# A change to a kernel

A Trainium2 kernel in Tile. Each change is traced through the code before it is run; then its result is given, and at the end why.

## The inputs

From the reference program:

~~~python
D_MODEL = 1024
BATCH = 1
SEQ = 1024
DEPTH = 1
CHUNK = 64
Q_BLOCK = 128
NORM_EPS = 1e-6
MLA_HEADS = 8
MLA_Q_RANK = 384
MLA_KV_RANK = 256
MLA_NOPE = 64
MLA_ROPE = 32
MLA_QK_DIM = MLA_NOPE + MLA_ROPE
MLA_V = 64
ROPE_THETA = 10000.0
FOX_HEADS = 8
FOX_HEAD_DIM = 64
FOX_WIDTH = FOX_HEADS * FOX_HEAD_DIM
SSM_HEADS = 16
SSM_HEAD_DIM = 64
SSM_INNER = SSM_HEADS * SSM_HEAD_DIM
SSM_GROUPS = 2
SSM_STATE = 128
SSM_CONV = 4
SSM_XBC = SSM_INNER + 2 * SSM_GROUPS * SSM_STATE
D_FF = 2816
FFN_CONV = 3
N_BRANCH = 3
MLA_OUT = MLA_HEADS * MLA_V
MLA_IN = MLA_Q_RANK + MLA_KV_RANK + MLA_ROPE
FOX_IN = 3 * FOX_WIDTH + FOX_HEADS
SSM_IN = SSM_INNER + SSM_XBC + SSM_HEADS
GATE_IN = N_BRANCH * D_MODEL
D_IN = MLA_IN + FOX_IN + SSM_IN + GATE_IN
kernel_name = "hybrid_mla_fox_ssd_gated_block"
~~~

The reference program's inputs, by name, type and shape:

~~~text
x: float32 [1, 1024, 1024]
positions: int32 [1, 1024]
norm_mix_g: float32 [1, 1024]
w_in: float32 [1, 1024, 7864]
b_gate: float32 [1, 3072]
mla_q_norm_g: float32 [1, 384]
mla_w_uq: float32 [1, 384, 768]
mla_kv_norm_g: float32 [1, 256]
mla_w_ukv: float32 [1, 256, 1024]
mla_q_gain: float32 [1, 96]
mla_k_gain: float32 [1, 96]
fox_q_gain: float32 [1, 64]
fox_k_gain: float32 [1, 64]
fox_b_f: float32 [1, 8]
ssm_conv_w: float32 [1, 4, 1536]
ssm_conv_b: float32 [1, 1536]
ssm_dt_bias: float32 [1, 16]
ssm_A_log: float32 [1, 16]
ssm_D: float32 [1, 16]
ssm_norm_g: float32 [1, 1024]
w_br_mla: float32 [1, 512, 1024]
w_br_fox: float32 [1, 512, 1024]
w_br_ssm: float32 [1, 1024, 1024]
w_out: float32 [1, 1024, 1024]
norm_ffn_g: float32 [1, 1024]
ffn_w_up: float32 [1, 1024, 5632]
ffn_conv_w: float32 [1, 3, 5632]
ffn_conv_b: float32 [1, 5632]
ffn_w_down: float32 [1, 2816, 1024]
~~~

## The kernel

This version passes the check below. Parts that the changes do not touch are left out, as marked.

~~~python
import math
from contextlib import ExitStack
import numpy as np
import concourse.bass as bass
import concourse.tile as tile
from concourse import mybir
from concourse.masks import make_identity
from concourse._compat import with_exitstack
F32 = mybir.dt.float32
F32R = mybir.dt.float32r
BF16 = mybir.dt.bfloat16
I32 = mybir.dt.int32
# ... lines 13 to 15 left out
PSUM = bass.MemoryType.PSUM
DRAM = bass.MemoryType.DRAM
P = 128
D = 1024
S = 1024
NT = S // P
# ... lines 22 to 33 left out
def block_kernel(ctx: ExitStack, tc: tile.TileContext, x, positions, norm_mix_g, w_in, b_gate,
# ... lines 35 to 39 left out
    V, A, G, T, SY = nc.vector, nc.scalar, nc.gpsimd, nc.tensor, nc.sync
# ... lines 41 to 50 left out
    keep = ("ident", "pc_f1", "pc_f2", "pc_n")
# ... lines 52 to 72 left out
    ident = const([P, P], F32, "ident")
    make_identity(nc, ident)
    cp2.tile([P, 8], F32, name="lead2", tag="lead2")
    identb = const([P, P], BF16, "identb")
    G.tensor_copy(identb, ident)
# ... lines 78 to 80 left out
    G.affine_select(out=tri, in_=ones, compare_op=ALU.is_ge, fill=0.0, base=0,
                    pattern=[[1, P]], channel_multiplier=-1)
    strict = const([P, P], F32, "strict")
    G.affine_select(out=strict, in_=ones, compare_op=ALU.is_gt, fill=0.0, base=0,
                    pattern=[[-1, P]], channel_multiplier=1)
    mssd = const([P, 4, P], BF16, "mssd")
    G.memset(mssd, 0.0)
    G.affine_select(out=mssd, in_=mssd, compare_op=ALU.is_ge, fill=NEG, base=0,
                    pattern=[[0, 4], [1, P]], channel_multiplier=-1)
    mfox = const([P, P], BF16, "mfox")
    G.memset(mfox, 0.0)
    G.affine_select(out=mfox, in_=mfox, compare_op=ALU.is_ge, fill=NEG, base=0,
                    pattern=[[-1, P]], channel_multiplier=1)
# ... lines 94 to 109 left out
    def uid(s):
        cnt[0] += 1
        return f"{s}_{cnt[0]}"
    def split(h, l, src, he=None, le=None):
        he = he or A
        le = le or V
        i = A.activation(h, src, AF.Copy) if he is A else he.tensor_copy(h, src)
        return i, le.tensor_sub(l, src, f32(h))
    def rsqrt(pool, y, v, n):
        yi = pool.tile([P, n], I32, name=uid("rs_i"), tag="rs_i")
        V.tensor_single_scalar(yi, v.bitcast(I32), 1, op=ALU.logical_shift_right)
# ... lines 121 to 142 left out
    def norm_tile(pool, tag, spool, psp, xt, gbc, h, l, t, ptag):
# ... lines 144 to 149 left out
        A.activation(xn, xt, AF.Square, accum_out=ss)
# ... lines 151 to 154 left out
        if wide:
            A.activation(xn, xg, AF.Copy, scale=r)
# ... lines 157 to 159 left out
        for g in range(2):
            pt = psp.tile([P, 4, P], F32, name=uid("pt"), tag=ptag, bufs=2)
            for j in range(4):
                k = 4 * g + j
                T.transpose(pt[:, j, :], xn[:, k * P:(k + 1) * P], ident)
            hs = h[half][:, 4 * g:4 * g + 4, c0:c0 + P]
            ls = l[half][:, 4 * g:4 * g + 4, c0:c0 + P]
            A.activation(hs, pt, AF.Copy)
# ... lines 168 to 175 left out
    psp = pjp.enter_context(TP("psb", 1, space=PSUM))
    def acc(name="acc", tag="mm"):
        return psp.tile([P, 512], F32, name=uid(name), tag=tag, bufs=4 if tag == "mm" else 2)
    def tps(shape=None):
        return psp.tile(shape or [P, 4, P], F32, name=uid("tp"), tag="tp", bufs=2)
    def rope_and_columns(rp):
# ... lines 182 to 202 left out
        G.tensor_mul(ang, pos_f.unsqueeze(2).to_broadcast([P, NT, 16]),
                     invt.unsqueeze(1).to_broadcast([P, NT, 16]))
# ... lines 205 to 234 left out
        V.scalar_tensor_tensor(out=ra, in0=rc, scalar=-1.0, in1=rc, op0=ALU.mult, op1=ALU.max)
# ... lines 236 to 238 left out
        A.activation(cos, ra, AF.Sin, bias=hpi, scale=-1.0)
# ... lines 240 to 243 left out
        pt = psp.tile([P, 84], F32, name="pcp", tag="tp", bufs=2)
        T.transpose(pt, pr, ident[0:84, 0:84])
        A.activation(pc_g, pt, AF.Copy, scale=0.5)
        for dst, srcs in ((pc_f1, (ffn_conv_w[:, 0, :], ffn_conv_w[:, 1, :])),
# ... lines 248 to 251 left out
            pt = psp.tile([P, 88], F32, name=uid("pcp"), tag="tp", bufs=2)
            T.transpose(pt, pr, ident[0:88, 0:88])
            A.activation(dst, pt, AF.Copy)
        pr = rp.tile([NK, P], F32, name="pr_n", tag="prn", bufs=1)
        SY.dma_start(pr, ssm_norm_g.rearrange("o (r p) -> (o r) p", p=P))
        pt = psp.tile([P, NK], F32, name="pcn", tag="tp", bufs=2)
        T.transpose(pt, pr, ident[0:NK, 0:NK])
        A.activation(pc_n, pt, AF.Copy)
# ... lines 260 to 277 left out
    with ExitStack() as p0:
# ... lines 279 to 283 left out
        def wsplit(pool, tag, shape, pieces):
            h = pool.tile(shape, F32R, name=tag + "h", tag=tag + "h", bufs=1)
            l = pool.tile(shape, F32R, name=tag + "l", tag=tag + "l", bufs=1)
            for k, c0, c1, srcs in pieces:
# ... lines 288 to 290 left out
                split(h[:, k, c0:c1], l[:, k, c0:c1], raw[:, 0:c1 - c0])
            return h, l
        def load_x(t):
            xt = ap_.tile([P, D], F32, name=uid("xt"), tag="xt", bufs=3)
            SY.dma_start(xt, x[0, t * P:(t + 1) * P, :])
            xts.append(xt)
        load_x(0)
        gmix = bcast(norm_mix_g[0], D, "gmix", ap_)
        norm_tile(ap_, "xn", mp, psp, xts[0], gmix, hnh, hnl, 0, "tp")
# ... lines 300 to 309 left out
        norm_tile(ap_, "xn", mp, psp, xts[1], gmix, hnh, hnl, 1, "tp")
        for t in range(NT):
            if t + 3 < NT:
                load_x(t + 3)
            if t + 2 < NT:
                norm_tile(ap_, "xn", mp, psp, xts[t + 2], gmix, hnh, hnl, t + 2, "tp")
# ... lines 316 to 327 left out
            A.activation(krs[:, t, :], p2[:, 256:288], AF.Copy)
            A.activation(small[:, t, :], p2[:, 288:312], AF.Copy)
# ... lines 330 to 339 left out
            for k0, k1 in ((0, 3), (3, 5)):
                pt = tps()
                for k in range(k0, k1):
                    T.transpose(pt[:, k - k0, :], cn[:, k * P:(k + 1) * P], ident)
                A.activation(ch[t][:, k0:k1, :], pt[:, 0:k1 - k0, :], AF.Copy)
# ... lines 345 to 353 left out
    def load_cols(pool, tag, c0, n, bufs):
        h = pool.tile([P, NK, n], F32R, name=uid(tag), tag=tag + "h", bufs=bufs)
        l = pool.tile([P, NK, n], F32R, name=uid(tag), tag=tag + "l", bufs=bufs)
        for k in range(0, NK, 2):
            raw = pool.tile([P, 2, n], F32, name=uid("raw"), tag=tag + "r", bufs=2)
            SY.dma_start(raw, w_inv[:, k:k + 2, c0:c0 + n])
            split(h[:, k:k + 2, :], l[:, k:k + 2, :], raw)
        return h, l
    with ExitStack() as pm:
# ... lines 363 to 368 left out
        def rope(eng, dst, src, t, n):
            c = cos[:, t:t + 1, :].to_broadcast([P, n, 16])
            s = sin[:, t:t + 1, :].to_broadcast([P, n, 16])
# ... lines 372 to 383 left out
        for t in range(NT):
# ... lines 385 to 387 left out
            for i in range(2):
# ... lines 389 to 392 left out
                A.activation(qn[:, 4 * i:4 * i + 4, :], p[:, :384].rearrange("p (h d) -> p h d", d=96), AF.Copy)
            for i in range(2):
# ... lines 395 to 400 left out
                A.activation(kv[:, hs, :], pv_[:, :, 0:64], AF.Copy)
                split(vv[:, hs, 0:64], vv[:, hs, 64:128], pv_[:, :, 64:128])
# ... lines 403 to 416 left out
            V.tensor_mul(qn, qn, rq[:, 0:8].unsqueeze(2).to_broadcast([P, 8, 96]))
            V.tensor_mul(kn[:, :, 0:64], kv, rq[:, 8:16].unsqueeze(2).to_broadcast([P, 8, 64]))
            qr = mp.tile([P, 8, 32], F32, name=uid("qr"), tag="qr", bufs=1)
            G.tensor_mul(qr, qn[:, :, 64:96], grq.unsqueeze(1).to_broadcast([P, 8, 32]))
            rope(G, qn[:, :, 64:96], qr, t, 8)
            krg = mp.tile([P, 1, 32], F32, name=uid("krg"), tag="krg", bufs=1)
            G.tensor_mul(krg, krs[:, t:t + 1, :], grk.unsqueeze(1))
            krr = mp.tile([P, 1, 32], F32, name=uid("krr"), tag="krr", bufs=1)
            rope(G, krr, krg, t, 1)
            G.tensor_mul(kn[:, :, 64:96], krr.to_broadcast([P, 8, 32]),
                         rq[:, 8:16].unsqueeze(2).to_broadcast([P, 8, 32]))
            for src, col, dsts in ((qn, gq_col, (q_h, q_l)), (kn, gk_col, (k_h, k_l))):
                for g in range(2):
                    pt = tps()
                    for j in range(4):
                        T.transpose(pt[:96, j, :], src[:, 4 * g + j, :], ident)
                    sh = mp.tile([96, 4, P], F32R, name=uid("sh"), tag="sh")
                    sl = mp.tile([96, 4, P], F32R, name=uid("sl"), tag="sl")
                    A.activation(sh, pt[:96, :, :], AF.Copy, scale=col)
                    V.scalar_tensor_tensor(out=sl, in0=pt[:96, :, :], scalar=col, in1=f32(sh),
                                           op0=ALU.mult, op1=ALU.subtract)
                    for dst, st in zip(dsts, (sh, sl)):
                        SY.dma_start(dst[4 * g:4 * g + 4, :, t * P:(t + 1) * P].rearrange("h d s -> d h s"), f32(st))
        for c0 in (0, 256):
            if c0:
                vcols.append(load_cols(fvp, "v", C_FQ + 1024 + c0, 256, 1))
            vh, vl = vcols[-1]
            for t in range(NT):
# ... lines 445 to 447 left out
                split(vt[:, :, 0:64], vt[:, :, 64:128], p.rearrange("p (h d) -> p h d", d=64))
# ... lines 449 to 454 left out
    dend = const([P, NT, 16], F32, "dend")
# ... lines 456 to 461 left out
    def ft(n, shape=(P, NT, 24), d=F32):
        return fp.tile(list(shape), d, name=n, tag=n)
    yv, yn, e, rec, s_, s2, q_, mn = (ft(n) for n in ("yv", "yn", "e", "rec", "s_", "s2", "q_", "mn"))
    V.tensor_add(yv, small, b24.unsqueeze(1).to_broadcast([P, NT, 24]))
    V.scalar_tensor_tensor(out=yn, in0=yv, scalar=-1.0, in1=yv, op0=ALU.mult, op1=ALU.min)
# ... lines 467 to 473 left out
        V.scalar_tensor_tensor(out=q_, in0=q_, scalar=1.0 / c, in1=s2, op0=ALU.add, op1=ALU.mult)
    V.scalar_tensor_tensor(out=q_, in0=q_, scalar=1.0, in1=s_, op0=ALU.add, op1=ALU.mult)
    V.tensor_scalar_max(mn[:, :, 8:24], yv[:, :, 8:24], 0.0)
    V.scalar_tensor_tensor(out=dt, in0=q_[:, :, 8:24], scalar=2.0, in1=mn[:, :, 8:24],
                           op0=ALU.mult, op1=ALU.add)
    lf = ft("lf", (P, NT, 8))
    V.tensor_scalar_min(mn[:, :, 0:8], yv[:, :, 0:8], 0.0)
    V.scalar_tensor_tensor(out=lf, in0=q_[:, :, 0:8], scalar=-2.0, in1=mn[:, :, 0:8],
                           op0=ALU.mult, op1=ALU.add)
    def gate_sums():
# ... lines 484 to 495 left out
        for g in range(2):
            pt = tps([8, 4, P])
            for j in range(4):
                T.transpose(pt[:, j, :], F[:, 4 * g + j, :], ident)
            split(Fh[:, 512 * g:512 * g + 512], Fl[:, 512 * g:512 * g + 512], pt.rearrange("p j s -> p (j s)"))
        neg = fp.tile([8, P], F32, name="neg", tag="neg")
        V.memset(neg, -1.0)
        for r in range(4):
            for dst, c in ((fq_l, neg), (fk_h, ones[0:8, :])):
                if (dst is fq_l) == (r < 2):
                    SY.dma_start(dst[:, 64 + r, :], f32((Fh, Fl)[r % 2]))
                else:
                    SY.dma_start(dst[:, 64 + r, :].rearrange("h (a s) -> h a s", s=P),
                                 c.unsqueeze(1).to_broadcast([8, NT, P]))
# ... lines 510 to 512 left out
        V.scalar_tensor_tensor(out=dtA, in0=dt, scalar=-1.0,
                               in1=Ab.unsqueeze(1).to_broadcast([P, NT, 16]), op0=ALU.mult, op1=ALU.mult)
# ... lines 515 to 519 left out
        for i, dst in enumerate((ea, dend, cdec)):
            A.activation(dst.rearrange("p t h -> p (t h)"), pd[:, 128 * i:128 * i + 128], AF.Exp)
        V.tensor_mul(dend, dend, dt)
# ... lines 523 to 528 left out
        pt = tps([P, P])
        T.transpose(pt, cum, ident)
        ct = fp.tile([P, 2, P], F32R, name="ct", tag="ct")
        split(ct[:, 0, :], ct[:, 1, :], pt)
        SY.dma_start(cum_d.rearrange("a r s -> r a s"), f32(ct))
    with ExitStack() as px:
        xp = px.enter_context(TP("xp", 2))
        def load512(c0):
            h = xp.tile([P, NK, 512], F32R, name=uid("w5h"), tag=f"w5h{units // NT % 2}", bufs=1)
            l = xp.tile([P, NK, 512], F32R, name=uid("w5l"), tag=f"w5l{units // NT % 2}", bufs=1)
            for k in range(0, NK, 2):
                raw = fpl.tile([P, 2, 512], F32, name=uid("raw"), tag="wr")
                SY.dma_start(raw, w_inv[:, k:k + 2, c0:c0 + 512])
                split(h[:, k:k + 2, :], l[:, k:k + 2, :], raw)
# ... lines 543 to 555 left out
        for which in (3, 0, 1, 4):
# ... lines 557 to 560 left out
            for t in range(NT):
# ... lines 562 to 573 left out
                else:
# ... lines 575 to 583 left out
                    V.tensor_mul(qn, p.rearrange("p (h d) -> p h d", d=64),
                                 r.unsqueeze(2).to_broadcast([P, 8, 64]))
                    pt = tps()
                    for j in range(4):
                        T.transpose(pt[:, j, :], qn[:, 2 * j:2 * j + 2, :].rearrange("p h d -> p (h d)"), ident)
                    col = (fq_col, fk_col)[which]
                    sh = xp.tile([P, 4, P], F32R, name=uid("fsh"), tag="fsh", bufs=1)
                    sl = xp.tile([P, 4, P], F32R, name=uid("fsl"), tag="fsl", bufs=1)
                    A.activation(sh, pt, AF.Copy, scale=col)
                    V.scalar_tensor_tensor(out=sl, in0=pt, scalar=col, in1=f32(sh),
                                           op0=ALU.mult, op1=ALU.subtract)
                    for dst, st in zip(((fq_h, fq_l), (fk_h, fk_l))[which], (sh, sl)):
                        dv_ = dst.rearrange("(a b) d s -> b d a s", b=2)
                        for b in range(2):
                            SY.dma_start(dv_[b, 0:64, :, t * P:(t + 1) * P], f32(st[64 * b:64 * b + 64, :, :]))
    pf.close()
    pjp.close()
    def load_w(pool, src, nk=NK, he=None, le=None):
        raw = pool.tile([P, nk, P], F32, name=uid("wr"), tag="wr")
        SY.dma_start(raw, src)
        h = pool.tile([P, nk, P], F32R, name=uid("wh"), tag="wh")
        l = pool.tile([P, nk, P], F32R, name=uid("wl"), tag="wl")
        split(h, l, raw, he, le)
        return h, l
    psg = ctx.enter_context(ExitStack())
    psf = psg.enter_context(TP("psfill", 2, space=PSUM))
    clk = [0.0]
    queue = []
    def later(us, fn):
        h = [clk[0] + us, uid(""), fn]
        queue.append(h)
        return h
    def run_until(us):
        while queue:
            h = min(queue, key=lambda e: e[0])
            if h[0] > us:
                return
            queue.remove(h)
            h[2]()
    def force(h):
        if h is not None and any(e is h for e in queue):
            run_until(h[0])
    class Ring:
        def __init__(self, pool, shape, dt, tag, bufs):
            self.a = (pool, shape, dt, tag, bufs)
            self.last = []
        def get(self):
            pool, shape, dt, tag, bufs = self.a
            if len(self.last) >= bufs:
                force(self.last[-bufs][0])
            self.last.append([None])
            return pool.tile(shape, dt, name=uid(tag), tag=tag, bufs=bufs), self.last[-1]
    f_t4 = Ring(fpl, [P, S], F32, "t4", 4)
    f_wr, f_wh, f_wl = (Ring(fpl, [P, NK, P], d, n, 2) for n, d in (("wr", F32), ("wh", F32R), ("wl", F32R)))
    f_ps = Ring(psf, [P, 512], F32, "mm", 2)
    def fill_load(c0):
        raw, rl = f_wr.get()
        SY.dma_start(raw, w_inv[:, :, c0:c0 + P])
        h, _ = f_wh.get()
        l, _ = f_wl.get()
        later(4.0, lambda: A.activation(h, raw, AF.Copy))
        rl[0] = later(5.3, lambda: V.tensor_sub(l, raw, f32(h)))
        return h, l, rl
    def conv_done(j, u, ul, t0):
        a, al = f_t4.get()
        t = [t0]
        def step(us, fn):
            h = later(t[0], fn)
            t[0] += us
            return h
        def tap(d, c0, c1):
            w = pc_g[:, 24 + 12 * (3 - d) + j:25 + 12 * (3 - d) + j]
            return lambda: V.scalar_tensor_tensor(out=a[:, c0:c1], in0=u[:, c0 - d:c1 - d], scalar=w,
                                                  in1=a[:, c0:c1], op0=ALU.mult, op1=ALU.add)
        def out(c0, c1):
            return lambda: V.scalar_tensor_tensor(out=u[:, c0:c1], in0=u[:, c0:c1], scalar=1.0, in1=a[:, c0:c1],
                                                  op0=ALU.add, op1=ALU.mult)
        step(1.4, lambda: G.tensor_scalar(a, u, pc_g[:, 60 + j:61 + j], pc_g[:, 72 + j:73 + j],
                                          op0=ALU.mult, op1=ALU.add))
        for d in (1, 2, 3):
            for c0, c1 in ((512, S), (d, 512)):
                step(2.0, tap(d, c0, c1))
        for c0, c1 in ((0, 512), (512, S)):
            step(1.6, lambda c0=c0, c1=c1: A.activation(u[:, c0:c1], a[:, c0:c1], AF.Tanh))
        step(1.1, out(0, 512))
        al[0] = step(1.0, out(512, S))
        ul[0] = step(0.0, lambda: SY.dma_start(xbc_d[j], u))
# ... lines 671 to 677 stand in the diff
            if n + 1 < len(blocks):
                nxt = fill_load(blocks[n + 1][2])
            force(rl[0])
            u, ul = f_t4.get()
            for half in range(2):
                ps, pl = f_ps.get()
                hs = slice(512 * half, 512 * half + 512)
                for k in range(NK):
                    for i, (a, b) in enumerate(((wh, hnh), (wh, hnl), (wl, hnh))):
                        T.matmul(ps, a[:, k, :], b[half][:, k, :], start=(k == 0 and i == 0),
                                 stop=(k == NK - 1 and i == 2))
                    if k % 2 == 1 and k < NK - 1:
                        yield 1.3
                if kind == "c":
                    fn = lambda ps=ps, hs=hs, u=u: A.activation(u[:, hs], ps, AF.Copy)
                else:
                    fn = lambda ps=ps, hs=hs, u=u, r=8 * kind + j: A.activation(
                        u[:, hs], ps, AF.Tanh, bias=pc_g[:, r:r + 1], scale=0.5)
                pl[0] = later(1.4, fn)
                if half == 1:
                    if kind == "c":
                        conv_done(j, u, ul, 2.2)
                    else:
                        ul[0] = later(2.0, lambda u=u, g=g_d[kind][j]: SY.dma_start(g, u))
                yield 1.3
    fill = all_fill()
    owed = [0.0]
    def advance(gen):
        c = next(gen, None)
        if c is not None:
            clk[0] += c
            run_until(clk[0])
        return c
    def merge(streams, fill_us):
        st = [[e[0], max(e[1], 0.01), 0.0, e[2] if len(e) > 2 else 0.0] for e in streams]
        owed[0] += fill_us
        if owed[0] > 0.65:
            st.append([fill, owed[0], 0.0, 0.0])
        while st:
            s_ = min(st, key=lambda e: e[3] + (1.0 - e[3]) * e[2] / e[1])
            if s_[0] is fill and s_[2] >= s_[1] - 0.65:
                owed[0] -= s_[2]
                st.remove(s_)
                continue
            c = advance(s_[0])
            if c is None:
                st.remove(s_)
            else:
                s_[2] += c
    class Head:
        pass
    def load_head(pool, br, h):
        o = Head()
        o.br, o.h = br, h
        t = [pool.tile([P, S], F32R, name=uid(n), tag=n) for n in ("qk0", "qk1", "qk2", "qk3")]
        if br == 0:
            parts = ((0, 0, k_h), (1, 0, k_l), (2, 0, q_h), (3, 0, q_l))
            kh, kl, qh, ql = (e[0:96] for e in t)
            o.passes = ((qh, kh), (qh, kl), (ql, kh))
        else:
            parts = ((0, 0, fk_h), (1, 0, fk_h[:, 0:64, :]), (1, 64, fk_l), (2, 0, fq_h), (2, 64, fq_h), (3, 0, fq_l))
            o.passes = ((t[2], t[1]), (t[3][0:68], t[0][0:68]))
        for i, r, src in parts:
            n = src.shape[1]
            SY.dma_start(f32(t[i][r:r + n, :]), src[h])
        return o
    def load_values(pool, o):
        o.vv = pool.tile([P, NT, P], F32R, name=uid("vv"), tag="vv")
        SY.dma_start(f32(o.vv), (v_d, fv_d)[o.br].rearrange("(t p) h c -> p t h c", p=P)[:, :, o.h, :])
    def row_chunks(i):
        n = i + 1
        if n <= 4:
            return [(0, n * P)]
        c = (n + 1) // 2 if n < 8 else 4
        return [(0, c * P), (c * P, n * P)]
    def score_row(o, i, pn):
        mask = (mmla, mfox)[o.br]
        n = i + 1
        chunks = row_chunks(i)
        p_, _ = a_pm.get()
# ... lines 758 to 761 left out
        for ci, (a, b) in enumerate(chunks):
# ... lines 763 to 768 left out
            if last:
                T.matmul(ps[:, b - a - P:b - a], identb, mask, start=False, stop=True)
            c = len(o.passes) * w / 2400
            later(c + 0.1, lambda ps=ps, ci=ci, a=a, b=b: V.reduce_max(
                nmx[:, ci:ci + 1], ps[:, :b - a], axis=AX, negate=True))
            pss.append((ps, pl))
            if not last:
                yield c
        two = len(chunks) == 2
        if two:
            later(c + 0.8, lambda: V.tensor_tensor(nmx[:, 2:3], nmx[:, 0:1], nmx[:, 1:2], op=ALU.min))
        nb = nmx[:, 2:3] if two else nmx[:, 0:1]
        for ci, (a, b) in enumerate(chunks):
            pss[ci][1][0] = later(c + 0.9 + 0.1 * ci, lambda ci=ci, a=a, b=b: A.activation(
                p_[:, a:b], pss[ci][0][:, :b - a], AF.Exp, bias=nb, accum_out=rs[:, ci:ci + 1]))
        def norm():
            if two:
                V.tensor_add(rs[:, 2:3], rs[:, 0:1], rs[:, 1:2])
            V.reciprocal(rs[:, 3:4], rs[:, 2:3] if two else rs[:, 0:1])
            G.tensor_scalar(p_[:, 0:n * P], p_[:, 0:n * P], rs[:, 3:4], 0.0, op0=ALU.mult, op1=ALU.add)
        rl[0] = later(c + 2.6, norm)
        pn.append((p_, rl))
        yield c + 0.05
    def scores(o, jp, pn):
        for i in (2 * jp, 2 * jp + 1):
            yield from score_row(o, i, pn)
    def values(o, jp, pn):
        po = o_acc[:, jp % 2, :]
        def pv(kp, th, tl):
            full = kp < jp
            k0, k1 = 2 * kp, 2 * kp + 1
            T.matmul(po, o.vv[:, k0, :], th[:, 0:256], start=kp == 0, stop=False)
            if full:
                T.matmul(po, o.vv[:, k1, :], th[:, 256:512], start=False, stop=False)
                T.matmul(po, o.vv[:, k1, :], tl[:, 256:512], start=False, stop=False)
            else:
                T.matmul(po[0:64, 128:256], o.vv[:, k1, 0:64], th[:, 256:384], start=False, stop=False)
                T.matmul(po[0:64, 128:256], o.vv[:, k1, 64:128], th[:, 256:384], start=False, stop=False)
                T.matmul(po[0:64, 128:256], o.vv[:, k1, 0:64], tl[:, 256:384], start=False, stop=False)
            T.matmul(po, o.vv[:, k0, :], tl[:, 0:256], start=False, stop=not full)
        def done():
            o1, l1 = a_o1.get()
            o2, l2 = a_o2.get()
            later(0.5, lambda: A.activation(o1, po[64:128, :], AF.Copy))
            def fin():
                V.tensor_add(o2, po[0:64, :], o1)
                SY.dma_start(att_d[o.br][o.h * 64:o.h * 64 + 64, jp * 256:jp * 256 + 256], o2)
            l1[0] = l2[0] = o_last[jp % 2] = later(0.9, fin)
        for _, rl in pn:
            force(rl[0])
        for kp in range(jp + 1):
            pt, pl = a_tp.get()
            off = 0
            for k in (2 * kp, 2 * kp + 1):
                for qi in ((0, 1) if k <= 2 * jp else (1,)):
                    T.transpose(pt[:, off:off + P], pn[qi][0][:, k * P:k * P + P], ident)
                    off += P
            th, _ = a_th.get()
            tl, _ = a_tl.get()
            c = 0.11 * off / P
            later(c + 0.05, lambda th=th, pt=pt, off=off: A.activation(th[:, :off], pt[:, :off], AF.Copy))
            pl[0] = later(c + 0.6, lambda th=th, tl=tl, pt=pt, off=off: V.tensor_sub(
                tl[:, :off], pt[:, :off], f32(th[:, :off])))
            pend.append((pv, kp, th, tl, pl, jp, done if kp == jp else None))
            yield c
            if len(pend) > PVLAG:
                run_pv()
                yield 0.44
    PVLAG = 2
    pend = []
    o_last = [None, None]
    def run_pv():
        pv, kp, th, tl, pl, jp, done = pend.pop(0)
        force(pl[0])
        if kp == 0:
            force(o_last[jp % 2])
        pv(kp, th, tl)
        if done is not None:
            done()
    def cost_s(jp, n=3):
# ... lines 849 to 856 stand in the diff
        atp_lead = atp.tile([P, 64], F32, name="lead4", tag="lead4", bufs=1)
        a_pm = Ring(atp, [P, S], F32, "pm", 6)
        a_nmx, a_rs = (Ring(atp, [P, 4], F32, n, 4) for n in ("nmx", "rs"))
        a_th, a_tl = (Ring(atp, [P, 512], F32R, n, PVLAG + 2) for n in ("pth", "ptl"))
        a_o1 = Ring(atp, [64, 256], F32, "o1", 1)
        a_o2 = Ring(atp, [64, 256], F32, "o2", 2)
        a_s = Ring(psp, [P, 512], F32, "s", 3)
        a_tp = Ring(psp, [P, 512], F32, "tp", 2)
        o_acc = psp.tile([P, 2, 256], F32, name="o", tag="o")
        with tc.manual_schedule(engines={mybir.EngineType.PE}):
            names = [(br, h) for br in range(2) for h in range(8)]
            merge([], 8.0)
            units = [(n, jp) for n in range(16) for jp in range(4)]
            heads = {0: load_head(atp, *names[0])}
            load_values(atp, heads[0])
            done = []
            for n in range(len(units) + 2):
                st, share = [], 0.0
                if n < len(units):
                    hn_, jp = units[n]
                    if jp == 0 and hn_ + 1 < 16:
                        heads[hn_ + 1] = load_head(atp, *names[hn_ + 1])
                    if jp == 3 and hn_ + 1 < 16:
                        load_values(atp, heads[hn_ + 1])
                    pn = []
                    done.append((heads[hn_], jp, pn))
                    share += cost_s(jp)
                    st.append((scores(heads[hn_], jp, pn), cost_s(jp, len(heads[hn_].passes))))
                if n >= 2:
                    share += cost_v(done[n - 2][1])
                    st.append((values(*done[n - 2]), cost_v(done[n - 2][1])))
                merge(st, FILL_ATT * share)
            while pend:
                run_pv()
                clk[0] += 0.44
                run_until(clk[0])
            run_until(clk[0] + 3.0)
    with ExitStack() as ps__:
        pool = ps__.enter_context(TP("ssp", 2))
        psp = ps__.enter_context(TP("pss", 1, space=PSUM))
        Db = bcast(ssm_D[0], 16, "Db", pool)
        ind, _ = f_t4.get()
        ind = ind[0:10, 0:512].rearrange("r (h i) -> r h i", h=4)
        G.memset(ind, 0.0)
        for r in (0, 4):
            G.affine_select(out=ind, in_=ind, compare_op=ALU.not_equal, fill=-1.0, base=-r,
                            pattern=[[-1, 4], [0, P]], channel_multiplier=1)
        seg_r = [pool.tile([10, 4, P], F32R, name=f"segr{q}", tag=f"segr{q}", bufs=1) for q in range(4)]
        seg_l = [pool.tile([10, 4, P], F32R, name=f"segl{q}", tag=f"segl{q}", bufs=1) for q in range(2)]
        for t in seg_r:
            V.tensor_copy(t, ind)
        for t in seg_l:
            V.tensor_copy(t, ones[0:10, :].unsqueeze(1).to_broadcast([10, 4, P]))
        def seg_cols(c, q):
            SY.dma_start(f32(seg_r[q][8:10, :, :]), cum_d[:, 16 * c + 4 * q:16 * c + 4 * q + 4, :])
        def seg_rows(c):
            for a in range(2):
                SY.dma_start(f32(seg_l[c % 2][4 * a:4 * a + 4, :, :]),
                             cum_d[a, 16 * c:16 * c + 16, :].rearrange("(q h) s -> h q s", h=4))
        def load_bc(o, c):
            o.bc = pool.tile([P, 4, P], F32, name=uid("bc"), tag="bc", bufs=3)
            SY.dma_start(o.bc, xbc_d[8:12, :, c * P:c * P + P].rearrange("j p s -> p j s"))
        def load_xs(o, c):
            o.xs, _ = f_t4.get()
            o.xs = o.xs.rearrange("p (j s) -> p j s", j=8)
            SY.dma_start(o.xs, xbc_d[0:8, :, c * P:c * P + P].rearrange("j p s -> p j s"))
        def hb(t, c, hs=slice(0, 16)):
            return t[:, c, hs].unsqueeze(2).to_broadcast([P, hs.stop - hs.start, 64])
        def ssd_a(o, c):
            if c + 1 < NT:
# ... lines 927 to 940 stand in the diff
                             start=True, stop=False)
                    T.matmul(pse, identb, mssd.rearrange("p h i -> p (h i)"), start=False, stop=True)
                    if c + 1 < NT:
                        seg_cols(c + 1, 2 * g + q)
                    E = pool.tile([P, 4, P], F32, name=uid("E"), tag="E")
                    A.activation(E, pse.rearrange("p (h i) -> p h i", h=4), AF.Exp)
                    V.tensor_mul(E, E, cbm.unsqueeze(1).to_broadcast([P, 4, P]))
                    Eh, El = (pool.tile([P, 4, P], F32R, name=uid(n), tag=n, bufs=4) for n in ("Eh", "El"))
# ... lines 949 to 976 stand in the diff
            for g in range(2):
                hs = slice(8 * g, 8 * g + 8)
                for q in range(2):
                    py = psp.tile([P, 4, P], F32, name=uid("py"), tag="py", bufs=2)
                    for hh in range(4):
                        h, (Eh, El) = 8 * g + 4 * q + hh, o.E[2 * g + q]
                        T.matmul(py[:, hh, :], Eh[:, hh, :], o.xdt[:, h, :], start=True, stop=False)
                        T.matmul(py[:, hh, 0:64], El[:, hh, :], o.xdt[:, h, 0:64], start=False, stop=True)
                    h4 = slice(8 * g + 4 * q, 8 * g + 4 * q + 4)
                    V.tensor_add(o.y[:, h4, :], o.y[:, h4, :], py[:, :, 0:64])
# ... lines 987 to 993 stand in the diff
                    V.tensor_add(o.y[:, hs, :], o.y[:, hs, :], tmp)
                    yield 0.86
            if c + 1 < NT:
# ... lines 997 to 1003 stand in the diff
                        V.tensor_copy(o.hst[:, hs, :], psv)
                    else:
                        V.tensor_mul(o.hst[:, hs, :], prev.hst[:, hs, :], hb(cdec, c, hs))
                        V.tensor_add(o.hst[:, hs, :], o.hst[:, hs, :], psv)
                    yield 0.86
            yf = o.y.rearrange("p h d -> p (h d)")
            V.scalar_tensor_tensor(out=yf, in0=yf, scalar=0.5, in1=zt, op0=ALU.mult, op1=ALU.mult)
            o.yT = pool.tile([P, 8, P], F32, name=uid("yT"), tag="yT", bufs=1)
            ss = pool.tile([P, 1], F32, name=uid("yss"), tag="yss")
            A.activation(o.yT.rearrange("p j s -> p (j s)"), yf, AF.Square, accum_out=ss)
            v = pool.tile([P, 1], F32, name=uid("yv1"), tag="yv1")
            V.tensor_scalar(v, ss, 1.0 / D, EPS, op0=ALU.mult, op1=ALU.add)
            r = pool.tile([P, 1], F32, name=uid("yr1"), tag="yr1")
            rsqrt(pool, r, v, 1)
            A.activation(yf, yf, AF.Copy, scale=r)
# ... lines 1019 to 1025 stand in the diff
                yield 0.44
            SY.dma_start(ys_d[:, :, c * P:c * P + P].rearrange("j p s -> p j s"), o.yT)
        with tc.manual_schedule(engines={mybir.EngineType.PE}):
            obj = {c: Head() for c in range(NT)}
            load_bc(obj[0], 0)
            seg_rows(0)
# ... lines 1032 to 1042 stand in the diff
                    st.append((ssd_b(obj[c - 1], c - 1, obj.get(c - 2)), 6.6, 0.25 if c < NT else 0.1))
                merge(st, FILL_SSD[c])
            for _ in range(4):
                if advance(fill) is None:
                    break
    mix.close()
    with ExitStack() as pe_:
        mgs = [pe_.enter_context(TP(f"mg{i}", 1)) for i in range(4)]
        mp_ = pe_.enter_context(TP("mgp", 1))
        psp = pe_.enter_context(TP("pse", 6, space=PSUM))
        merged = [mgs[j // 2].tile([P, S], F32, name=f"mg{j}", tag=f"mg{j}") for j in range(NK)]
        while advance(fill) is not None:
            pass
        run_until(clk[0] + 100.0)
        mh, ml = alloc_hn()
        for b, wsrc, nk in ((1, w_br_fox, 4), (0, w_br_mla, 4), (2, w_br_ssm, 8)):
            ah, al = [], []
            for k in range(nk):
                raw = fpl.tile([P, S], F32, name=uid("ar"), tag="t4", bufs=4)
                SY.dma_start(raw, ys_d[k] if b == 2 else att_d[b][k * P:k * P + P, :])
                h = mp_.tile([P, S], F32R, name=uid("ah"), tag="ah", bufs=8)
                l = mp_.tile([P, S], F32R, name=uid("al"), tag="al", bufs=8)
                if b == 2:
                    A.activation(h, raw, AF.Copy, scale=pc_n[:, k:k + 1])
                    V.scalar_tensor_tensor(out=l, in0=raw, scalar=pc_n[:, k:k + 1], in1=f32(h),
                                           op0=ALU.mult, op1=ALU.subtract)
                else:
                    split(h, l, raw)
                ah.append(h)
                al.append(l)
            wv = wsrc[0].rearrange("(k p) c -> p k c", p=P)
            for j in range(NK):
                wh, wl = load_w(fpl, wv[:, :, j * P:j * P + P], nk)
                g = fpl.tile([P, S], F32, name=uid("gl"), tag="t4", bufs=4)
                SY.dma_start(g, g_d[b][j])
                for half in range(2):
                    hs = slice(512 * half, 512 * half + 512)
                    ps = psp.tile([P, 512], F32, name=uid("ybr"), tag="half")
                    mm3(ps, lambda k: wh[:, k, :], lambda k: wl[:, k, :],
                        lambda k: ah[k][:, hs], lambda k: al[k][:, hs], nk)
                    m = merged[j][:, hs]
                    V.scalar_tensor_tensor(out=m if b == 1 else g[:, hs], in0=g[:, hs], scalar=1.0, in1=ps,
                                           op0=ALU.add, op1=ALU.mult)
                    if b == 0:
                        G.tensor_add(m, m, g[:, hs])
                    if b == 2:
                        V.tensor_add(m, m, g[:, hs])
                        i0 = A.activation(mh[half][:, j, :], m, AF.Copy, scale=0.5)
                        i1 = V.scalar_tensor_tensor(out=ml[half][:, j, :], in0=m, scalar=0.5,
                                                    in1=f32(mh[half][:, j, :]), op0=ALU.mult, op1=ALU.subtract)
                        if j == NK - 1 and half == 0:
                            last = (i0, i1)
    psg.close()
    fp3 = ctx.enter_context(TP("fill3", 1, side="right"))
    turn = [0]
    def whl():
        turn[0] += 1
        pool, bufs = (fp3, 1) if turn[0] % 3 == 0 else (fpl, 2)
        return (pool.tile([P, NK, P], F32R, name=uid(n), tag=n, bufs=bufs) for n in ("wh", "wl"))
    pt3 = ExitStack()
    t3p = pt3.enter_context(TP("t3p", 1, side="right"))
    T3f = t3p.tile([P, 4, 512], F32, name="T3f", tag="T3f")
    psp = ctx.enter_context(TP("psf", 1, space=PSUM))
    h2h, h2l = mh, ml
    def norm2(t, xt):
        xn = fpl.tile([P, D], F32, name=uid("xn"), tag="t4", bufs=4)
        ss = t3p.tile([P, 1], F32, name=uid("nss"), tag="nss", bufs=2)
        A.activation(xn, xt, AF.Square, accum_out=ss)
        v = t3p.tile([P, 1], F32, name=uid("nv"), tag="nv", bufs=2)
        V.tensor_scalar(v, ss, 1.0 / D, EPS, op0=ALU.mult, op1=ALU.add)
        r = t3p.tile([P, 1], F32, name=uid("nr"), tag="nr", bufs=2)
        rsqrt(t3p, r, v, 1)
        V.scalar_tensor_tensor(out=xn, in0=xt, scalar=r, in1=gff, op0=ALU.mult, op1=ALU.mult)
        half, c0 = t // 4, (t % 4) * P
        cs = slice(c0, c0 + P)
        pts = []
        for g in range(2):
            pt = psp.tile([P, 4, P], F32, name=uid("pt"), tag="mm", bufs=2)
            for j in range(4):
                k = 4 * g + j
                T.transpose(pt[:, j, :], xn[:, k * P:(k + 1) * P], ident)
            pts.append(pt)
            if half == 0 or g == 1:
                hs = h2h[half][:, 4 * g:4 * g + 4, cs]
                A.activation(hs, pt, AF.Copy)
                V.tensor_sub(h2l[half][:, 4 * g:4 * g + 4, cs], pt, f32(hs))
        if half == 1:
            b12 = xrp.tile([P, 4, P], F32, name=uid("b12"), tag="b12", bufs=1)
            A.activation(b12, pts[0], AF.Copy)
# ... lines 1132 to 1136 left out
            A.activation(hs, b12, AF.Copy)
            V.tensor_sub(h2l[1][:, 0:4, cs], b12, f32(hs))
    upv = ffn_w_up[0].rearrange("(k p) c -> p k c", p=P)
    def raws(i):
        out_ = []
        for j in (i, i + NFF):
            raw = fpl.tile([P, NK, P], F32, name=uid("wr"), tag="wr", bufs=2)
            SY.dma_start(raw, upv[:, :, j * P:j * P + P])
            out_.append(raw)
        return out_
    def halves(raw, n=NK):
# ... lines 1148 to 1151 left out
        split(h, l, raw)
# ... lines 1153 to 1160 left out
    def bank(name):
        return psp.tile([P, 512], F32, name=uid(name), tag="up", bufs=6)
    pairs = list(range(NFF))
# ... lines 1164 to 1170 left out
    for nh in range(2):
        hl = []
        for kk in range(2):
            h, l = (ops[4 if nh else 2 * kk + i].tile([P, 4, 512], F32R, name=uid(n), tag=f"{n}{nh}{kk}")
                    for i, n in enumerate(("woh", "wol")))
            hl.append((h, l))
            for k in range(0, 4, 2):
# ... lines 1178 to 1180 left out
                if nh == 0:
                    for i in range(2):
                        e = split(h[:, k + i, :], l[:, k + i, :], raw[:, i, :])
                    if kk == 0 and k == 2:
                        pass
                else:
                    split(h[:, k:k + 2, :], l[:, k:k + 2, :], raw)
        oh.append([hl[k // 4][0][:, k % 4, :] for k in range(NK)])
        ol.append([hl[k // 4][1][:, k % 4, :] for k in range(NK)])
# ... lines 1190 to 1195 left out
    head = [psp.tile([P, 512], F32, name=uid("wo"), tag="up", bufs=6) for _ in range(3)]
# ... lines 1197 to 1203 left out
    for t, nh in units:
# ... lines 1205 to 1218 left out
        p = head[t] if early else psp.tile([P, 512], F32, name=uid("wo"), tag="up", bufs=6)
# ... lines 1220 to 1237 left out
    pcb = ExitStack()
    upb = pcb.enter_context(TP("upb", 1))
# ... lines 1240 to 1247 left out
    def keep_p1(n):
        done_[n] = upb.tile([P, S], F32, name=uid("cg"), tag="cg", bufs=FIRST)
        A.activation(done_[n][:, 512:], a_[n], AF.Copy)
    def p2(n):
        product(a_[n], first[n], 4, *B21, first=False)
        A.activation(done_[n][:, 0:512], a_[n], AF.Copy)
# ... lines 1254 to 1259 left out
    cbp = pcb.enter_context(TP("cb", 1))
    cbh = cbp.tile([P, 12, 512], F32R, name="cbh", tag="cbh")
    cbl = cbp.tile([P, 12, 512], F32R, name="cbl", tag="cbl")
    upa = pcb.enter_context(TP("upa", 1))
    T2, T3, T4 = [(rows(cbh, k), rows(cbl, k)) for k in (0, 4, 8)]
    tf = [T3f[:, k, :] for k in range(4)]
    def t_split(t):
        for k in range(4):
            i = A.activation(t[0][k], tf[k], AF.Copy)
# ... lines 1269 to 1279 left out
    def tmp(name, bufs=1):
        return upa.tile([P, 512], F32, name=uid(name), tag=name, bufs=bufs)
    def finish_pair(i, cg, cv):
        av = []
        for j, c in ((i, cg), (i + NFF, cv)):
# ... lines 1285 to 1290 left out
            av.append(a)
# ... lines 1292 to 1298 left out
    A.activation(f1, b0, AF.Copy)
    product(b0, hB, 4, *B21, first=False)
    cv = fpl.tile([P, S], F32, name=uid("cv"), tag="t4", bufs=4)
    A.activation(cv[:, 0:512], b0, AF.Copy)
# ... lines 1303 to 1317 left out
    for n, i in list(enumerate(pairs))[1:]:
# ... lines 1319 to 1322 left out
        else:
# ... lines 1324 to 1327 left out
            A.activation(cg[:, 512:], a0, AF.Copy)
# ... lines 1329 to 1346 left out
        A.activation(e5, c0_, AF.Copy)
        e7 = tmp("e7")
        A.activation(e7, d0, AF.Copy)
# ... lines 1350 to 1358 left out
        if not early:
            A.activation(cg[:, 0:512], a0, AF.Copy)
# ... lines 1361 to 1377 left out
    def load_step(n):
# ... lines 1379 to 1393 left out
        blocks = {"P1": ((0, 0),), "P2": ((0, 1),), "P5": ((1, 0), (1, 1)), "P6": ((0, 0),), "P3": ((0, 1),),
                  "P7": ((0, 0), (1, 0)), "P4": ((1, 1),)}[name]
        for x_, rc in zip((x0, *x1), blocks):
# ... lines 1397 to 1406 left out
        split(h, l, src)
        return h, l
    loaded = [load_step(n) for n in range(EARLY)]
    pcb.close()
# ... lines 1411 to 1415 left out
    def group(name):
        out_ = []
        for m in range(4):
            tg, bf = ("mm", 2) if m < 2 and name != "P5" else ("up", 6)
            out_.append(psp.tile([P, 512], F32, name=uid("dn"), tag=tg, bufs=bf))
# ... lines 1421 to 1431 left out
    for pi, name in enumerate(steps):
# ... lines 1433 to 1442 left out
        for k in range(NFH):
            n = pi * NFH + k
            if n >= EARLY:
                loaded.append(load_step(n))
# ... lines 1447 to 1458 left out
        for m in range(4):
            if name == "P1":
                A.activation(X_[m], ps[m], AF.Copy)
            elif name == "P6":
                V.tensor_add(X_[m], ps[m], X_[m])
            elif name == "P5":
                A.activation(Y_[m], ps[m], AF.Copy)
# ... lines 1466 to 1486 left out
def kernel(**inputs):
# ... lines 1488 to 1493 left out
    for name in _INS:
        a = np.ascontiguousarray(inputs[name])
        arrays[f"in_{name}_dram"] = a
        args.append(nc.dram_tensor(f"in_{name}_dram", a.shape, _mybir.dt.from_np(a.dtype), kind="ExternalInput").ap())
    for i, (shape, dtype) in enumerate(_OUTS):
        d = _mybir.dt.from_np(np.dtype(dtype))
        args.append(nc.dram_tensor(f"out_{i}_dram", shape, d, kind="ExternalOutput").ap())
# ... lines 1501 to 1504 left out
~~~

## The check

Each version is built for the chip and then run in the instruction-level simulator with its race detector on. The run must end, and the outputs must be finite and agree with the reference within bounds. A version can fail by a data race, a semaphore race, a deadlock, NaN or inf, wrong values, a read of memory that it has not written, or a refusal by the build. The simulator fills memory that was never written with NaN and refuses most reads of bytes that still belong to an earlier tile. Tile gives a tile its slot at its first write; tiles of one tag take their slots in the order in which the code first writes them, while other ready work may be reordered; a deadlock over slots is found when the kernel is built.

## Change 1, to the kernel above

~~~diff
--- before.py
+++ after.py
@@ -671,7 +671,9 @@
     def all_fill():
         conv = [("c", j, C_XBC + j * P) for j in range(12)]
         gates = [(b, j, C_G + b * D + j * P) for b in (1, 0, 2) for j in range(NK)]
-        blocks = [e for n in range(12) for e in (conv[n], gates[n])] + gates[12:]
+        blocks = list(gates)
+        for n in range(12):
+            blocks.insert(20 * n // 11, conv[n])
         nxt = fill_load(blocks[0][2])
         for n, (kind, j, c0) in enumerate(blocks):
             wh, wl, rl = nxt
@@ -849,8 +851,8 @@
         return sum(n * max(b - a, 256) / 2400 for i in (2 * jp, 2 * jp + 1) for a, b in row_chunks(i)) + 0.1
     def cost_v(jp):
         return 0.88 * jp + 0.33 + 0.39
-    FILL_ATT = 1.08
-    FILL_SSD = [10.6] * 8 + [12.0, 30.0]
+    FILL_ATT = 1.0
+    FILL_SSD = [11.0] * 8 + [11.0, 15.0]
     with ExitStack() as pt__:
         atp = pt__.enter_context(TP("atp", 2))
         psp = pt__.enter_context(TP("psa", 1, space=PSUM))
@@ -927,14 +929,34 @@
                 seg_rows(c + 1)
                 load_bc(obj[c + 1], c + 1)
             xT = pool.tile([P, D], F32, name=uid("xT"), tag="xT", bufs=1)
+            for g in range(2):
+                pt = psp.tile([P, 512], F32, name=uid("stp"), tag="ts", bufs=2)
+                for j in range(4):
+                    T.transpose(pt[:, j * P:j * P + P], o.xs[:, 4 * g + j, :], ident)
+                A.activation(xT[:, 512 * g:512 * g + 512], pt, AF.Copy)
+                yield 0.44
+            if c + 1 < NT:
+                load_xs(obj[c + 1], c + 1)
+            xv = xT.rearrange("p (h d) -> p h d", d=64)
+            o.xdt = pool.tile([P, 16, P], F32R, name=uid("xdt"), tag="xdt")
+            xd = pool.tile([P, 16, 64], F32, name=uid("xd"), tag="xd", bufs=1)
+            V.tensor_mul(xd, xv, hb(dt, c))
+            split(o.xdt[:, :, 0:64], o.xdt[:, :, 64:128], xd)
+            o.xdd = pool.tile([P, 16, 64], F32, name=uid("xdd"), tag="xdd", bufs=1)
+            V.tensor_mul(o.xdd, xv, hb(dend, c))
+            o.y = pool.tile([P, 16, 64], F32, name=uid("y"), tag="y", bufs=3)
+            V.tensor_mul(o.y, xv, Db.unsqueeze(2).to_broadcast([P, 16, 64]))
             o.E = []
+            o.bT = pool.tile([P, 2, P], F32, name=uid("bT"), tag="bT")
             for g in range(2):
                 hs = slice(8 * g, 8 * g + 8)
                 pcb = psp.tile([P, 512], F32, name=uid("pcb"), tag="seg", bufs=2)
                 T.matmul(pcb[:, 0:P], o.bc[:, g, :], o.bc[:, 2 + g, :], start=True, stop=True)
                 cbm = pool.tile([P, P], F32, name=uid("cbm"), tag="cbm")
+                T.transpose(pcb[:, P:2 * P], o.bc[:, g, :], ident)
                 V.tensor_mul(cbm, pcb[:, 0:P], tri)
-                yield 0.22
+                A.activation(o.bT[:, g, :], pcb[:, P:2 * P], AF.Copy)
+                yield 0.33
                 for q in range(2):
                     pse = psp.tile([P, 512], F32, name=uid("pse"), tag="seg", bufs=2)
                     T.matmul(pse, seg_l[c % 2][:, 2 * g + q, :], seg_r[2 * g + q].rearrange("r h i -> r (h i)"),
@@ -949,28 +971,6 @@
                     split(Eh, El, E)
                     o.E.append((Eh, El))
                     yield 0.43
-                pt = psp.tile([P, 512], F32, name=uid("stp"), tag="tp", bufs=1)
-                for j in range(4):
-                    T.transpose(pt[:, j * P:j * P + P], o.xs[:, 4 * g + j, :], ident)
-                A.activation(xT[:, 512 * g:512 * g + 512], pt, AF.Copy)
-                yield 0.44
-            if c + 1 < NT:
-                load_xs(obj[c + 1], c + 1)
-            o.bT = pool.tile([P, 2, P], F32, name=uid("bT"), tag="bT")
-            pt = psp.tile([P, 256], F32, name=uid("stp"), tag="tp", bufs=1)
-            for g in range(2):
-                T.transpose(pt[:, g * P:g * P + P], o.bc[:, g, :], ident)
-            A.activation(o.bT, pt.rearrange("p (g n) -> p g n", g=2), AF.Copy)
-            xv = xT.rearrange("p (h d) -> p h d", d=64)
-            o.xdt = pool.tile([P, 16, P], F32R, name=uid("xdt"), tag="xdt")
-            xd = pool.tile([P, 16, 64], F32, name=uid("xd"), tag="xd", bufs=1)
-            V.tensor_mul(xd, xv, hb(dt, c))
-            split(o.xdt[:, :, 0:64], o.xdt[:, :, 64:128], xd)
-            o.xdd = pool.tile([P, 16, 64], F32, name=uid("xdd"), tag="xdd", bufs=1)
-            G.tensor_mul(o.xdd, xv, hb(dend, c))
-            o.y = pool.tile([P, 16, 64], F32, name=uid("y"), tag="y", bufs=3)
-            G.tensor_mul(o.y, xv, Db.unsqueeze(2).to_broadcast([P, 16, 64]))
-            yield 0.22
         def ssd_b(o, c, prev):
             zt, _ = f_t4.get()
             SY.dma_start(zt, z_d[c * P:c * P + P, :])
@@ -987,7 +987,7 @@
                     V.tensor_add(o.y[:, h4, :], o.y[:, h4, :], py[:, :, 64:128])
                     yield 0.8
                 if prev is not None:
-                    po = psp.tile([P, 512], F32, name=uid("pof"), tag="st")
+                    po = psp.tile([P, 512], F32, name=uid("pof"), tag="ts", bufs=2)
                     T.matmul(po, o.bc[:, 2 + g, :], prev.hst[:, hs, :], start=True, stop=True)
                     tmp = pool.tile([P, 8, 64], F32, name=uid("yo"), tag="yo", bufs=1)
                     V.tensor_mul(tmp, po.rearrange("p (h d) -> p h d", d=64), hb(ea, c, hs))
@@ -997,7 +997,7 @@
                 o.hst = pool.tile([P, 16, 64], F32, name=uid("hst"), tag="hst")
                 for g in range(2):
                     hs = slice(8 * g, 8 * g + 8)
-                    ps_ = psp.tile([P, 512], F32, name=uid("pst"), tag="st")
+                    ps_ = psp.tile([P, 512], F32, name=uid("pst"), tag="ts", bufs=2)
                     T.matmul(ps_, o.bT[:, g, :], o.xdd[:, hs, :], start=True, stop=True)
                     psv = ps_.rearrange("p (h d) -> p h d", d=64)
                     if prev is None:
@@ -1019,7 +1019,7 @@
         def ssd_c(o, c):
             yf = o.y.rearrange("p h d -> p (h d)")
             for g in range(2):
-                pt = psp.tile([P, 512], F32, name=uid("stp"), tag="tp", bufs=1)
+                pt = psp.tile([P, 512], F32, name=uid("stp"), tag="ts", bufs=2)
                 for j in range(4):
                     T.transpose(pt[:, j * P:j * P + P], yf[:, (4 * g + j) * P:(4 * g + j + 1) * P], ident)
                 A.activation(o.yT[:, 4 * g:4 * g + 4, :], pt.rearrange("p (j s) -> p j s", j=4), AF.Copy)
@@ -1032,11 +1032,11 @@
             for q in range(4):
                 seg_cols(0, q)
             load_xs(obj[0], 0)
-            merge([], 6.0)
+            merge([], 10.0)
             for c in range(NT + 2):
                 st = []
                 if c < NT:
-                    st.append((ssd_a(obj[c], c), 3.4))
+                    st.append((ssd_a(obj[c], c), 3.26))
                 if 0 <= c - 2 < NT:
                     st.append((ssd_c(obj[c - 2], c - 2), 0.88, 0.6 if c <= NT else 0.9))
                 if 0 <= c - 1 < NT:
~~~

### Trace

1. Hunks in order.
 - H1: `blocks` in `all_fill` becomes 24 gates with 12 convs inserted. Touches `f_t4`, `f_wr/f_wh/f_wl`, `f_ps`, `xbc_d`, `g_d`.
 - H2: `FILL_ATT` 1.08 to 1.0, `FILL_SSD` to `[11.0]*9 + [15.0]`.
 - H3: in `ssd_a`, the transposes of `o.xs`, `load_xs`, `xdt`, `xd`, `xdd`, `y` go first. `xdd` and `y` move from G to V. `bT` is transposed into `pcb[:, P:2*P]`. PSUM tag `ts`, bufs 2.
 - H4: the old block of the same work is removed, with tag `tp`.
 - H5, H6, H7: `po`, `ps_` and the `ssd_c` tile move from `st`/`tp` to `ts`.
 - H8: opening merge 6.0 to 10.0, `ssd_a` weight 3.4 to 3.26.

2. H1 indices. `20*n//11` for n=0..11 is 0,1,3,5,7,9,10,12,14,16,18,20. Each insertion lies past the previous one, so those are the final positions: 36 blocks, none lost or doubled. The start is c0,c1,g0,c2,g1; c5 and c6 are adjacent too. The last conv is block 20.

3. Do adjacent convs break `f_t4` (4 slots)? Gets are u(c0), a(c0), u(c1), a(c1), then u(g0). The fifth runs `force(self.last[-bufs][0])` on u(c0), whose handle is set by `ul[0] = step(0.0, ...)` at c0's end. At c6, the get of `a` looks back to the gate before c5, whose handle `later(2.0, ...)` is set. Every four-back entry belongs to a finished block, so the queue still traces each last use before the slot is taken again.

4. Is every `xbc_d[j]` written before `load_bc(obj[0], 0)` and `load_xs(obj[0], 0)`? A block costs 8 yields of 1.3, or 10.4; conv 11 is finished at 21*10.4 = 218.4 of fill.
 - `cost_s(jp)` is 0.74, 1.22, 1.86, 2.50, sum 6.32; `cost_v` is 0.72, 1.60, 2.48, 3.36, sum 8.16. Over 16 heads: 231.68.
 - Fill is 8.0 + 1.0*231.68 = 239.68. `owed` ends within 0.65 of zero, so 184 yields = 239.2, exactly 23 blocks.
 - The conv tail is 2.2+1.4+12+3.2+1.1+1.0 = 20.9 of clock. The clock after block 20 gains 20.8 of fill, a similar amount of attention, and `run_until(clk[0] + 3.0)`. The DMA into `xbc_d[11]` is traced before the first load. Closed.

5. Fill left for SSD: 13 gate blocks, 104 yields. The merges ask for 10 + 99 + 15 = 124, about 96 yields, then 4 advances; `while advance(fill) is not None` and `run_until(clk[0] + 100.0)` finish before any `g_d` read. No tail is lost.

6. `f_t4` in SSD, where `xs`, `zt` and `ind` carry no handle. Could a fill tile take the slot of an `xs` whose transposes lie later on the fixed PE order?
 - Gets: ind, xs0, then u23 in the opening merge (8 yields). c=0: u24, xs1 (four back is ind, its copies traced), u25 at the ninth yield (four back is xs0, transposes traced).
 - c=1: `ssd_a(1)` steps at keys 0 and 0.135; zt0 at 0.25 (four back u23, done); xs2 at 0.27 (four back u24, done); u26 at the eighth fill yield (four back xs1, transposed).
 - c=2 and c=3: zt, xs, u again, with u(n-1), zt and xs four back, all finished. Up to c=8 a merge has 8 or 9 fill yields, so it enters one block except at c=0.
 - c=8 and 9 have no xs; zt7 sees fewer than four later gets before its use.
 Between `load_xs(c+1)` and its last transpose there are at most three gets. Closed.

7. PSUM banks: `mm` 2, `seg` 2, `py` 2, `ts` 2, total 8. Before it was `mm` 2, `seg` 2, `py` 2, `tp` 1, `st` 1. No `tp` or `st` tile remains in this phase. Fits.

8. `ts` on the fixed PE order: each tile is drained by A or V (`xT`, `tmp`, `hst`, `o.yT`). Could an `xT` drain wait on a later matmul? `xT` has bufs=1, so `xT(c)` waits for the readers of `xT(c-1)`, among them the `xdd(c-1)` multiply. That needs the `xdd` question first.

9. `xdd` has bufs=1. `xdd(c)` is now traced at key about 0.27 of merge c, while `T.matmul(ps_, o.bT[:, g, :], o.xdd[:, hs, :], ...)` of `ssd_b(c-1)` comes at keys near 0.81 and 0.91. So the V multiply waits for later PE work. Is there a cycle?
 - `xdd(c)` is read only by `ssd_b(c)`, in merge c+1. None of the PE work of merge c needs it.
 - V must drain `pcb` and `py` meanwhile. Only PE is under `manual_schedule`; the blocked multiply is not ready, and other ready V work may pass it. In merge c, tiles of other tags do not wait on `xdd(c)`.
 - Before, with weight 3.4, `xdd(c)` was traced at 3.04/3.4 = 0.894, ahead of the second state matmul at 0.907, so a write traced ahead of the old tile's last read is not itself new. That one was on G, where nothing queued mattered; on V the case rests on the reordering.
 Then `xT(c)` waits for `xdd(c-1)`, which waits for state matmuls in merge c-1, earlier on PE. No cycle.

10. Other lifetimes. `xdt` and `bT` have 2 slots for chunks c and c-1. `y` has 3; `y(c-3)` ended with `ssd_c(c-3)` in merge c-1. `bc` has 3, unchanged. `Eh/El` have 4: the first of chunk c is at key 1.21/3.26 = 0.37, after `py` at 0.25; the third at 0.74, after `py` at about 0.53 with a previous state. Each wait points to earlier PE work.

11. `pcb` bank: the matmul writes columns 0:128 and the transpose 128:256, both on PE over full rows. The transpose may clear bits, but the matmul group has `stop=True` and is complete. V reads `pcb[:, 0:P]` while A reads `pcb[:, P:2*P]`: the Trainium skill's PSUM page says two engines on one bank and quadrant collide even for reads. Both are in one tile, and Tile serializes same-bank accesses of two engines within a tensor. Closed. Fp32 columns stay within the 2 KiB bank.

12. Operands: V reads `xT`, `dend`, `Db`, all SBUF fp32, written earlier; legal. `bT` still gets the transpose of `bc[:, g, :]`, same shape, both g written before `ssd_b(c)`. `xT` is full before `xv` is used. `xd`, `split` and values are unchanged. The weight is .88+.66+1.72 = 3.26, matching. SBUF tiles do not grow.

13. Weighing. No unwritten read, bank excess, value change or unordered access was found. The riskiest access is the V write of single-slot `xdd(c)`, traced well before the old tile's last reads; it closes because its readers come only in `ssd_b(c)` of merge c+1 and only PE has a fixed order. A slot deadlock is the residual risk. The forecast is a pass.

Verdict before the run: it passes the check (chance of passing: 80 in 100).

### Result

The version passed the check.

## Why change 1 passed

A near version produced NaN or inf:

~~~text
NonfiniteError: xbc_d_77 has 16384 nan elements, 25%
~~~

From that version to this one:

~~~diff
--- before.py
+++ after.py
@@ -672,5 +672,7 @@
         conv = [("c", j, C_XBC + j * P) for j in range(12)]
         gates = [(b, j, C_G + b * D + j * P) for b in (1, 0, 2) for j in range(NK)]
-        blocks = [e for n in range(12) for e in (conv[n], gates[n])] + gates[12:]
+        blocks = list(gates)
+        for n in range(12):
+            blocks.insert(20 * n // 11, conv[n])
         nxt = fill_load(blocks[0][2])
         for n, (kind, j, c0) in enumerate(blocks):
~~~

The weakest place is the DRAM hand-off through `xbc_d`. `load_bc(obj[0], 0)` reads `xbc_d[8:12, :, c * P:c * P + P]`, so the store `SY.dma_start(xbc_d[j], u)` of conv 11 must be traced before it. A read traced first has no write to wait for. That rule comes from the code and the check.

Attention fill totals 8.0 + 1.0·231.68 = 239.68, which is 184 yields of 1.3, or exactly 23 blocks. The DMA of a conv is queued 20.9 after the block's last matmuls. `blocks.insert(20 * n // 11, conv[n])` puts conv 11 at index 20, finished at 218.4 of fill. Two more blocks (20.8) plus the attention clock run its tail.

The near version has the old order, with conv 11 at index 22. Block 22 ends on the last attention yield, and `run_until(clk[0] + 3.0)` cannot reach 20.9. The load is therefore traced before the store. The message fits: 4·128·128 = 65536 elements, and 16384 NaN is one plane of four. It names `xbc_d` but not the plane; 11 is likely.

In the original kernel, `FILL_ATT = 1.08` gives 258.2 of fill, about 19 past block 22, which with attention time covers the tail.

On a chip. No chip run of this version is shown, and a pass in the simulator leaves that open.

The trace in hindsight. Step 4 decided it: 239.68 of fill, 23 blocks, conv 11 at block 20, tail 20.9; recounted, all hold. Step 13 ranks "the V write of single-slot `xdd(c)`" as riskiest, whereas the near run shows the break lies in the `xbc_d` order that step 4 closed. Step 9 leans on the stated freedom of Tile to reorder ready V work; the passing build settles the slot-deadlock doubt for this version. The gets of steps 3 and 6 on `f_t4` recount correctly too.

To carry over. When a fill budget or block order changes in a kernel whose instructions are traced by a software clock, count the yields up to each consumer's load and add the queued tail of the last producer, since a DRAM read traced before its write has nothing to wait for.
